# A change to a kernel

A Trainium2 kernel in raw Bass. Each change is traced through the code before it is run; then its result is given, and at the end why.

## The inputs

From the reference program:

~~~python
D_MODEL = 1024
BATCH = 1
SEQ = 256
DEPTH = 2
LRU_WIDTH = 512
LRU_BLOCKS = 8
LRU_BLOCK = LRU_WIDTH // LRU_BLOCKS
LRU_C = 8.0
CONV_WIDTH = 4
RWKV_HEADS = 8
RWKV_HEAD = 64
RWKV_WIDTH = RWKV_HEADS * RWKV_HEAD
W_LORA = 64
A_LORA = 64
G_LORA = 128
LN_X_EPS = 1e-5 * RWKV_HEAD
MLSTM_HEADS = 8
MLSTM_HEAD = 128
MLSTM_WIDTH = MLSTM_HEADS * MLSTM_HEAD
MLSTM_CHUNK = 128
D_FF = 2816
N_EXPERTS = 8
TOP_K = 2
EXPERT_BLOCK = 256
RMS_EPS = 1e-6
EVEN_IN = 2 * LRU_WIDTH + 3 * RWKV_WIDTH + W_LORA + A_LORA + G_LORA
ODD_IN = 2 * MLSTM_WIDTH + 2 * MLSTM_HEADS
kernel_name = 'hybrid_rglru_rwkv7_mlstm_moe'
~~~

The reference program's inputs, by name, type and shape:

~~~text
x: float32 [1, 256, 1024]
l0_norm_mix: float32 [1024]
l0_w_in: float32 [1024, 2816]
l0_conv_w: float32 [4, 512]
l0_conv_b: float32 [512]
l0_gate_a_w: float32 [8, 64, 64]
l0_gate_a_b: float32 [512]
l0_gate_x_w: float32 [8, 64, 64]
l0_gate_x_b: float32 [512]
l0_lru_lambda: float32 [512]
l0_shift_mu: float32 [1792]
l0_w0: float32 [512]
l0_w_up: float32 [64, 512]
l0_a0: float32 [512]
l0_a_up: float32 [64, 512]
l0_g_up: float32 [128, 512]
l0_k_k: float32 [512]
l0_k_a: float32 [512]
l0_r_k: float32 [8, 64]
l0_ln_x_w: float32 [512]
l0_ln_x_b: float32 [512]
l0_w_out: float32 [1024, 1024]
l0_norm_ffn: float32 [1024]
l0_ffn_w1: float32 [1024, 2816]
l0_ffn_w3: float32 [1024, 2816]
l0_ffn_w2: float32 [2816, 1024]
l1_norm_mix: float32 [1024]
l1_w_in: float32 [1024, 2064]
l1_conv_w: float32 [4, 1024]
l1_conv_b: float32 [1024]
l1_wq: float32 [8, 128, 128]
l1_wk: float32 [8, 128, 128]
l1_wv: float32 [8, 128, 128]
l1_ig_b: float32 [8]
l1_fg_b: float32 [8]
l1_mh_norm_w: float32 [1024]
l1_w_out: float32 [1024, 1024]
l1_norm_ffn: float32 [1024]
l1_router: float32 [1024, 8]
l1_moe_w1: float32 [8, 1024, 2816]
l1_moe_w3: float32 [8, 1024, 2816]
l1_moe_w2: float32 [8, 2816, 1024]
final_norm: float32 [1024]
~~~

## The kernel

This version passes the check below. Parts that the changes do not touch are left out, as marked.

~~~python
from contextlib import ExitStack
import numpy as np
import concourse.bass as bass
from concourse import mybir
ALU = mybir.AluOpType
ACT = mybir.ActivationFunctionType
AX = mybir.AxisListType
F32 = mybir.dt.float32
I32 = mybir.dt.int32
U32 = mybir.dt.uint32
U8 = mybir.dt.uint8
P = 128
T = 256
D = 1024
KD = D // P
CH = T // P
# ... lines 17 to 20 left out
E = 8
# ... lines 22 to 26 left out
SLOTS = 96
PASSES = -(-T // SLOTS)
HALF = F // 2
QN = HALF // 4
NB = QN // 32
STAGES = 2 * E
UNITS = STAGES * KD
# ... lines 34 to 40 stand in the diff
                  ("l0_gate_x_b", 4), ("l0_lru_lambda", 4), ("l0_shift_mu", 14), ("l0_w0", 4),
                  ("l0_a0", 4), ("l0_k_k", 4), ("l0_k_a", 4), ("l0_r_k", 4), ("l0_ln_x_w", 4),
                  ("l0_ln_x_b", 4), ("l0_norm_ffn", 8), ("l1_norm_mix", 8), ("l1_conv_w", 32),
                  ("l1_conv_b", 8), ("l1_mh_norm_w", 8), ("l1_norm_ffn", 8), ("moe_norm", 8)]:
    VECS[_name] = NV
    NV += _n
EPS, MEAN_D, ONES, BLK, IDENT, BLKM, SU, FLOOR, IOTA, ROWS = [2 * (i > 0) + P * (i - (i > 0)) for i in range(10)]
# ... lines 48 to 54 stand in the diff
    c = np.zeros((P, NCONST), np.float32)
    c[:, IDENT:IDENT + P] = s == t
    c[:, BLK:BLK + P] = s // HD == t // HD
    c[:, ONES:ONES + P] = 1.0
    c[:, MEAN_D:MEAN_D + P] = 1.0 / D
    c[:, BLKM:BLKM + P] = (s // HD == t // HD) / HD
    c[:, SU:SU + P] = s < t
# ... lines 62 to 67 stand in the diff
    c[:, TOK], c[:, TOK + 1] = p + 1, p + 1 + P
    c[:, QUARTER], c[:, SIDE] = p // 32, p // 64
# ... lines 70 to 85 left out
def hybrid_rglru_rwkv7_mlstm_moe(nc, A, out):
    ctx = ExitStack()
    with ctx:
        def sb(name, shape, dt=F32):
            return ctx.enter_context(nc.sbuf_tensor(name, shape, dt))
        def sem(name):
            return ctx.enter_context(nc.semaphore(name))
        REG = RS * D
        W = sb("W", [P, 3 * REG])
        RA, RB, RC = 0, REG, 2 * REG
# ... lines 96 to 98 left out
        S = sb("S", [P, SN])
        cf = sb("cf", [P, NCONST])
        lm = sb("lm", [P, 2 * L], U8)
        vec = sb("vec", [P, NV])
        misc = sb("misc", [P, 96])
        rs = sb("rs", [P, T])
        ps = ctx.enter_context(nc.psum_tensor("ps", [P, 8, 512], F32))
# ... lines 106 to 112 left out
        def con(at, rows=slice(0, P), n=P):
            return cf[rows, at:at + n]
        WIN_BLOCKS = [(20, 2), (12, 2), (14, 2), (8, 4), (0, 4), (16, 4), (4, 4)]
        win = []
        at = RA
# ... lines 118 to 126 left out
        at = 0
# ... lines 128 to 193 left out
        at = 0
# ... lines 195 to 213 left out
        at = 0
        xg = view(S, take(E * KD * SLOTS), "p (e k s) -> p e k s", e=E, k=KD, s=SLOTS)
# ... lines 216 to 218 left out
        hidT = view(S, at0, "p (b t n) -> p b t n", b=2, t=3, n=QN)
        OHg = view(S, at0, "p (e c s) -> p e c s", e=E, c=CH, s=P)
        SG = view(S, take(E * T), "p (e t) -> p e t", e=E, t=T)
        OH = view(S, take(CH * E * SLOTS), "p (c e s) -> p c e s", c=CH, e=E, s=SLOTS)
        xtok = xn[:, :, :].rearrange("p (c k) t -> p c (k t)", c=CH)
# ... lines 224 to 226 left out
        landed, turned = SG[:, 0:3, :].rearrange("p e t -> p (e t)"), SG[:, 3:6, :].rearrange("p e t -> p (e t)")
        yback = view(S, 0, "p (a c n) -> p a c n", a=2, c=CH, n=D)
        UN = 2 * 4 * QN
        w13 = [view(W, UN * i, "p (w q n) -> p w q n", w=2, q=4, n=QN) for i in range(USLOTS)]
        at1 = UN * USLOTS
        w2t = [W[:, at1 + D * i:at1 + D * (i + 1)] for i in range(DSLOTS)]
        at1 += D * DSLOTS
        ye = W[:, at1:at1 + D]
        rt = W[:, at1 + D:at1 + D + 128].rearrange("p (n e) -> p n e", n=16)
# ... lines 236 to 241 left out
        junk = hidT[:, :, :, :].rearrange("p b t n -> p (b t n)")[:, 0:2048].rearrange("p (c n) -> p c n", c=4)
        vrow, tok4 = misc[:, 0:24], misc[:, 24:48]
        v6, t6, t7 = misc[:, 48:56], misc[:, 56:64], misc[:, 64:72]
        zero = S[:, 11584:11584 + D]
        gb = sb("gb", [8, 2])
# ... lines 247 to 252 stand in the diff
        x_rows = nc.dram_tensor("x_rows", (T + 1, D), F32, kind="Internal").ap()
        in_x, in_con, in_late = sem("in_x"), sem("in_con"), sem("in_late")
        in_d = [sem(f"in_d{i}") for i in range(DSLOTS)]
        in_win = in_d[0:7]
        in_wo0 = sem("in_wo0")
        in_u = [sem(f"in_u{i}") for i in range(USLOTS)]
        in_w1, in_w3, in_w2 = in_u[0:3], in_u[3:6], in_u[6:9]
        U_BASE, D_BASE = 2, 1
        in_xm, in_z, in_qkv, in_wo1, in_rt, in_wrt = sem("in_xm"), sem("in_z"), sem("in_qkv"), sem("in_wo1"), sem("in_rt"), sem("in_wrt")
        stored = sem("stored")
        in_x2, in_win2, in_small0 = in_xm, in_z, in_wo1
        in_m, IM0 = in_con, 32
        dve_seq, act_seq, pool_seq = sem("dve_seq"), sem("act_seq"), sem("pool_seq")
        sq_done, mean_done, root_done, xn_done = sem("sq_done"), sem("mean_done"), sem("root_done"), sem("xn_done")
        zeroed, sum_done = sem("zeroed"), sem("sum_done")
        proj, part, mixed, lgact = sem("proj"), sem("part"), sem("mixed"), sem("lgact")
        omm_done, lora_act, kk_sq, kk_sum, kk_root, kk_ready = [sem(n) for n in
            ("omm_done", "lora_act", "kk_sq", "kk_sum", "kk_root", "kk_ready")]
        z_done, sg_done, am_done, a_done, g_done, g_out, cum_done, e_done = [sem(n) for n in
            ("z_done", "sg_done", "am_done", "a_done", "g_done", "g_out", "cum_done", "e_done")]
        lam_exp, sp4_done, lgelu = sem("lam_exp"), sem("sp4_done"), sem("lgelu")
        conv0, lgate, lgate_out, lth, lroot, y_lru = [sem(n) for n in
            ("conv0", "lgate", "lgate_out", "lth", "lroot", "y_lru")]
        ops_done, tr_done, tr_out, pair_done, pair_out, xt_init, m_raw, low_done, scaled = [sem(n) for n in
            ("ops_done", "tr_done", "tr_out", "pair_done", "pair_out", "xt_init", "m_raw", "low_done", "scaled")]
        bonus_out = sem("bonus_out")
        zmm, zcp, xmm, xcp = sem("zmm"), sem("zcp"), sem("xmm"), sem("xcp")
        nv_done, nv_out, u_done, u_out, st_done, st_out, y_done, y_out = [sem(n) for n in
            ("nv_done", "nv_out", "u_done", "u_out", "st_done", "st_out", "y_done", "y_out")]
        ln_mm, ln_c, ln_sq, ln_root, bonus_mm, y_rw = [sem(n) for n in
            ("ln_mm", "ln_c", "ln_sq", "ln_root", "bonus_mm", "y_rw")]
        wo_done, res_done = sem("wo_done"), sem("res_done")
        up_done, silu_done, hid_done, down_done = [sem(n) for n in ("up_done", "silu_done", "hid_done", "down_done")]
        xw_done, raw_out, down_fin = sem("xw_done"), sem("raw_out"), sem("down_fin")
        gt_done, p1, rows_in, row_m, rows_done, gtr_done, gtok_out = [sem(n) for n in
            ("gt_done", "p1", "rows_in", "row_m", "rows_done", "gtr_done", "gtok_out")]
        xm_out, z_out, conv1, xc_done, qkv_done, qk_out, kv_out = [sem(n) for n in
            ("xm_out", "z_out", "conv1", "xc_done", "qkv_done", "qk_out", "kv_out")]
        kq_done, dlog_done, exp_done, sT_done, nd_done, nd_out = [sem(n) for n in
            ("kq_done", "dlog_done", "exp_done", "sT_done", "nd_done", "nd_out")]
        rden_done, rms_done, yt_done, ytr_done, y1_done = [sem(n) for n in
            ("rden_done", "rms_done", "yt_done", "ytr_done", "y1_done")]
        wrt_done, parts_out, ms_out = sem("wrt_done"), sem("parts_out"), sem("ms_out")
        lg_done, tk_done, tk_out, rt_exp_in, rt_exp, sel_done, pos_done, pos_out, slots_done, flag_done = [sem(n) for n in
            ("lg_done", "tk_done", "tk_out", "rt_exp_in", "rt_exp", "sel_done", "pos_done", "pos_out", "slots_done", "flag_done")]
        count_done = sem("count_done")
        oh_done, ohg_done, sgt_done, sg_out = [sem(n) for n in ("oh_done", "ohg_done", "sgt_done", "sg_out")]
        m_u, m_silu, m_hid, m_ht, m_d, m_yout, m_sc, m_add, m_gather, m_xg = [sem(n) for n in
            ("m_u", "m_silu", "m_hid", "m_ht", "m_d", "m_yout", "m_sc", "m_add", "m_gather", "m_xg")]
        pool_io, g_in, y_sent = sem("pool_io"), sem("g_in"), sem("y_sent")
        pos_shifted, PS0 = flag_done, 1
        xs_done, XS0 = lam_exp, 1
        y_half, YH0 = xt_init, 1
# ... lines 306 to 308 left out
        xg_done, XG0 = omm_done, 3
        ADDS = 4
        def adds(n, e):
            return 0 if n == 0 else ADDS + (2 * E + 2) * (n - 1) + 2 * e
        def xgs(n):
# ... lines 314 to 319 stand in the diff
            if g == 0:
                return ()
            if g == 1:
                turns = {3: (0,), 5: (1,), 6: (2,), 7: (3, 4)}
            elif g % 2:
# ... lines 325 to 336 left out
        def half(i):
            return slice(HD * i, HD * i + HD)
        @block.sync
        def _(sp):
# ... lines 341 to 345 left out
            for b, (j0, n) in enumerate(WIN_BLOCKS):
                if b:
                    sp.dma_start(win[b], w[:, :, j0 * P:(j0 + n) * P]).then_inc(in_win[b], 16)
                if b == 1:
                    sp.dma_start(cf[:, ONES:], A["cf"][:, ONES:]).then_inc(in_late, 16)
# ... lines 351 to 378 left out
            sp.dma_start(wqkv, A["wqkv"].rearrange("p (a h n) -> p a h n", a=3, h=8)).then_inc(in_qkv, 16)
            sp.wait_ge(down_done, NF)
            sp.dma_start(wgt, A["wgt"].rearrange("p (k n) -> p k n", k=KD)).then_inc(in_rt, 16)
            sp.dma_start(wrt, A["wrt"].rearrange("p (k e) -> p k e", k=KD)).then_inc(in_wrt, 16)
# ... lines 383 to 385 left out
            for h in range(8):
                sp.dma_start(m_all[:, h, :], m_rows[h:h + 1, :].broadcast_to([P, T])).then_inc(in_m, 16)
            sp.wait_ge(p1, 4)
# ... lines 389 to 398 stand in the diff
                    load_u(n, u + USLOTS)
            def refill_up(n, g):
                for k in range(KD):
                    refill_unit(n, g * KD + k)
            def refill_down(n, pair):
                for v in (2 * pair + DSLOTS, 2 * pair + 1 + DSLOTS):
                    if v < TILES:
                        sp.wait_ge(m_d, NB * E * n + pair + 1)
                        load_d(n, v)
            def first_refills():
                for g in range(STAGES):
                    for k in range(KD):
                        refill_unit(0, g * KD + k)
                        if g * KD + k == LAST:
                            sp.wait_ge(m_u, LAST + 1)
                            sp.dma_start(wrow, A["wf"].broadcast_to([P, D])).then_inc(in_wf, 16)
# ... lines 415 to 435 left out
            load_u(0, 8)
            for v in range(DSLOTS):
# ... lines 438 to 443 stand in the diff
                for n in range(1, PASSES):
                    sp.wait_ge(m_u, UNITS * n)
                    for i in range(USLOTS):
                        load_u(n, i)
                    sp.wait_ge(m_d, NB * E * n)
                    for v in range(DSLOTS):
                        load_d(n, v)
                    refills(n)
                sp.wait_ge(m_u, UNITS * PASSES)
                sp.dma_start(wrow, A["wf"].broadcast_to([P, D])).then_inc(in_wf, 16)
            for c, i in ((0, 0), (0, 1), (1, 0), (1, 1)):
                sp.wait_ge(xn_done, 3 * KD + 4 + 2 * c + i + 1)
                sp.dma_start(out[c * P:(c + 1) * P, 512 * i:512 * (i + 1)], xtok[:, c, 512 * i:512 * (i + 1)]).then_inc(stored, 16)
            sp.wait_ge(stored, 16 * 4)
        @block.gpsimd
        def _(pool):
            n = [0]
            def step(ins):
                n[0] += 1
                ins.then_inc(pool_seq, 1)
                pool.wait_ge(pool_seq, n[0])
# ... lines 465 to 467 left out
            nc.gpsimd.tensor_copy(XX[:, :, :, :, :].rearrange("p q x j t -> p (q x j) t"),
                                  con(EYE, n=L).unsqueeze(1).broadcast_to([P, 32, L])).then_inc(xt_init, 1)
            pool.wait_ge(e_done, 2)
            pool.wait_ge(ops_done, 1)
            for src, dst in ((Bm, Bs), (Kt, Ks)):
                nc.gpsimd.tensor_tensor(dst.rearrange("p j (c t) -> p (j c) t", c=NC), src[:, :, :].rearrange("p j (c t) -> p (j c) t", c=NC),
                                        DSC.rearrange("p j c -> p (j c)").unsqueeze(2).broadcast_to([P, 4 * NC, L]), ALU.mult).then_inc(scaled, 1)
            pool.wait_ge(m_raw, 2)
            for lv in range(2, LV):
                nc.gpsimd.tensor_tensor(ML[:, lv - 1].rearrange("p q j t -> p (q j) t"), M[:, :, :, :].rearrange("p q j t -> p (q j) t"),
                                        con(LOW + (lv - 1) * L, n=L).unsqueeze(1).broadcast_to([P, 16, L]), ALU.mult).then_inc(low_done, 1)
# ... lines 479 to 482 left out
            for i in range(2 * CH):
                pool.dma_start(y_rows[1 + P * i:1 + P * (i + 1), :], zero).then_inc(pool_io, 16)
            pool.wait_ge(pool_io, 16 * 5)
            pool.wait_ge(res_done, 16)
# ... lines 487 to 495 stand in the diff
            for c in range(CH):
# ... lines 497 to 513 stand in the diff
        @block.tensor
        def _(pe):
            def mm(o, l, r, start, stop, **kw):
                return nc.tensor.matmul(o, l, r, start=start, stop=stop, **kw)
# ... lines 518 to 521 left out
            def drained(turn):
# ... lines 523 to 525 left out
                elif i in SHIFTED:
                    pe.wait_ge(mixed, 2 * SHIFTED.index(i) + 2)
                else:
                    pe.wait_ge(lgact, 2 * (5, 6, 9, 10).index(i) + 2)
            def project(turn):
# ... lines 531 to 534 left out
                if turn >= 4:
                    drained(turn - 4)
# ... lines 537 to 898 left out
            def tokens(i):
                for c in range(CH):
                    for k in range(4):
                        ins = nc.tensor.transpose(ps[:, 4 + 2 * i + c, k * P:(k + 1) * P], x[:, 4 * i + k, c * P:(c + 1) * P], con(IDENT))
                    ins.then_inc(tk_done, 1)
# ... lines 904 to 907 left out
            ins.then_inc(lg_done, 1)
            tokens(1)
            pe.wait_ge(sel_done, 1)
            mm(ps[:, 0, 16:24], con(SU), rt[:, 12, :], True, True)
            mm(ps[:, 0, 24:32], con(ONES), rt[:, 12, :], True, False)
            mm(ps[:, 0, 24:32], con(SU), rt[:, 13, :], False, True).then_inc(pos_done, 1)
            pe.wait_ge(tk_out, 1)
            mm(ps[:, 4, 0:8], con(ONES), rt[:, 12, :], True, False)
            mm(ps[:, 4, 0:8], con(ONES), rt[:, 13, :], False, True).then_inc(count_done, 1)
            def gather_first(j):
                if j == 0:
                    pe.wait_ge(oh_done, 1)
                    pe.wait_ge(tk_out, 4)
                if j >= 2:
# ... lines 922 to 929 stand in the diff
                pe.wait_ge(oh_done, 2 * n + (1 if i == 0 else 2))
                if n:
                    pe.wait_ge(xs_done, XS0 + CH)
                o, w = (e1 - e0) * SLOTS, KD * n * len(GATHERS)
                for k in range(KD):
                    if i == 0:
                        bank, at = k // 2, (k % 2) * o
                    else:
                        bank, at = 6 + k % 2, 0
                        if k >= 2:
                            pe.wait_ge(m_xg, xgs(n) + 4 + 8 * (i - 1) + k - 1)
                        elif i == 2:
                            pe.wait_ge(m_xg, xgs(n) + 12)
                        else:
                            pe.wait_ge(sg_out, sgs(n) + 3 + k)
                    for c in range(CH):
                        rows = xsc[:, c, :].rearrange("p (m k) -> p k m", k=KD)[:, k, :] if i else xsc[:, c, k * P:(k + 1) * P]
                        ins = mm(ps[:, bank, at:at + o], rows,
                                 OH[:, c, e0:e1, :].rearrange("p e s -> p (e s)"), c == 0, c == 1)
                    if i or k % 2:
                        ins.then_inc(m_gather, 1)
            def slot_rows():
                pe.wait_ge(oh_done, 2)
# ... lines 953 to 956 left out
            def scatter_matrices(n):
# ... lines 958 to 963 left out
                for i in range(4):
                    if i >= 2:
                        pe.wait_ge(sg_out, sgs(n) + i - 1)
                    for u in range(2):
                        for c in range(CH):
# ... lines 969 to 984 stand in the diff
            def up(n, g):
# ... lines 986 to 1005 stand in the diff
                                         w13[u % USLOTS][:, w, q, :], k == 0, k == KD - 1)
                    ins.then_inc(m_u, 1)
                    if n == 0 and g == 0 and k < 2:
                        gather_first(k + 2)
                    for e2, p in pairs_behind(g, k) if n == 0 else ():
# ... lines 1011 to 1024 stand in the diff
                    if turn == 2 and n == 0 and e < E - 1:
                        for u in range(2):
                            h, b = divmod(2 * p + u, NB)
                            v = 2 * NB * e + 2 * p + u
# ... lines 1029 to 1040 left out
                ins.then_inc(m_d, 1)
# ... lines 1042 to 1050 left out
            def experts(n):
# ... lines 1052 to 1057 left out
                pe.wait_ge(m_xg, xgs(n) + 20)
# ... lines 1059 to 1070 left out
                                scatter(n, e, p - 1)
                for c in range(CH):
                    scatter(n, E - 1, c)
# ... lines 1074 to 1079 stand in the diff
                for n in range(1, PASSES):
                    pe.wait_ge(m_add, adds(n, 0))
                    experts(n)
        @block.scalar
        def _(act):
            n = [0]
            def step(ins):
                n[0] += 1
                ins.then_inc(act_seq, 1)
                act.wait_ge(act_seq, n[0])
            A_ = nc.scalar.activation
            act.dma_start(vec[:, :], A["vecs"]).then_inc(in_con, 16)
            act.dma_start(cf[:, 0:ONES], A["cf"][:, 0:ONES]).then_inc(in_con, 16)
            act.dma_start(lm[:, :], A["lm"]).then_inc(in_late, 16)
            act.dma_start(gb[:, :], A["gb"]).then_inc(in_late, 16)
# ... lines 1095 to 1257 left out
            def tokens_out(i):
                for c in range(CH):
                    act.wait_ge(tk_done, 2 * i + c + 1)
                    A_(xtok[:, c, 512 * i:512 * (i + 1)], ps[:, 4 + 2 * i + c, :], ACT.Copy).then_inc(tk_out, 1)
            tokens_out(0)
            act.wait_ge(ms_out, 1)
            A_(rt[:, 6, 4:6], rt[:, 6, 4:6], ACT.Sqrt, bias=con(EPS, n=1)).then_inc(root_done, 1)
            tokens_out(1)
            def gathered(n, i):
                e0, e1 = GATHERS[i]
                for k in range(KD):
                    if i == 0:
                        act.wait_ge(m_gather, xgs(n) + k // 2 + 1)
                        src = ps[:, k // 2 if n else 6 + k // 2 % 2, (k % 2) * (e1 - e0) * SLOTS:(k % 2 + 1) * (e1 - e0) * SLOTS]
                    else:
                        act.wait_ge(m_gather, xgs(n) + 4 + 8 * (i - 1) + k + 1)
                        src = ps[:, 6 + k % 2, 0:(e1 - e0) * SLOTS]
                    ins = A_(xg[:, e0:e1, k, :], src.rearrange("p (e s) -> p e s", e=e1 - e0), ACT.Copy, scale=col("moe_norm" if i else "l1_norm_ffn", k))
                    if i or k % 2:
                        ins.then_inc(m_xg, 1)
            def scatter_matrices(n):
                for i in range(4):
                    act.wait_ge(sgt_done, sgs(n) + i + 1)
# ... lines 1281 to 1301 stand in the diff
                    if i or e == E - 1:
                        ins.then_inc(m_yout, 1)
            def experts(n):
                if n:
                    gathered(n, 0)
# ... lines 1307 to 1320 left out
            act.wait_ge(rt_exp_in, 1)
            A_(rt[:, 6, 0:2], rt[:, 6, 0:2], ACT.Exp).then_inc(rt_exp, 1)
# ... lines 1323 to 1327 left out
            act.wait_ge(flag_done, 1)
            over = act.value_load(flag[0:1, 0:1], min_val=0, max_val=1)
            experts(0)
            with act.If(over != 0):
# ... lines 1332 to 1339 stand in the diff
                act.wait_ge(xn_done, 3 * KD + 2 * c + i + 1)
                A_(junk[:, 2 * c + i, :], xtok[:, c, 512 * i:512 * (i + 1)], ACT.Square, accum_out=fsum[:, 2 * c + i:2 * c + i + 1]).then_inc(sq_done, 1)
# ... lines 1342 to 1345 left out
        def _(dve):
            V = nc.vector
            n = {}
            def step(ins, s=dve_seq):
                n[s.name] = n.get(s.name, 0) + 1
                ins.then_inc(s, 1)
                dve.wait_ge(s, n[s.name])
# ... lines 1353 to 1448 left out
            def pair(i):
                c2, kind = divmod(i, 3)
                dve.wait_ge(pair_done, i + 1)
                for par in range(2):
                    q, src = 2 * c2 + par, ps[:, 4 + 2 * (i % 2) + par, :]
# ... lines 1454 to 1673 left out
            iota8 = cf[:, IOTA:IOTA + 8]
# ... lines 1675 to 1687 left out
            V.tensor_copy(rt[:, 6, 4:6], ps[:, 1, 8:32:16]).then_inc(ms_out, 1)
# ... lines 1689 to 1691 left out
            dve.wait_ge(pos_done, 1)
            step(V.tensor_tensor(rt[:, 14:16, :], rt[:, 14:16, :], ps[:, 0, 16:32].rearrange("p (c e) -> p c e", c=CH), ALU.add))
            def gather_matrices(es, scaled):
                for e in es:
                    for c in range(CH):
                        if scaled:
                            ins = V.tensor_scalar(OH[:, c, e, :], con(IOTA, n=SLOTS), rt[:, 14 + c, e:e + 1], rt[:, 6, 4 + c:5 + c], ALU.is_equal, ALU.mult)
                        else:
                            ins = V.tensor_scalar(OH[:, c, e, :], con(IOTA, n=SLOTS), rt[:, 14 + c, e:e + 1], None, ALU.is_equal)
                ins.then_inc(oh_done, 1)
            def row_matrices(es):
                for e in es:
# ... lines 1704 to 1719 stand in the diff
            for c in range(CH):
                ins = V.tensor_scalar(rt[:, c, :], rt[:, c, :], con(TOK + c, n=1), None, ALU.add)
            step(ins)
            step(V.tensor_tensor(rt[:, 6, 0:2], rt[:, 2:4, 1], rt[:, 2:4, 0], ALU.subtract))
            step(V.tensor_tensor(rt[:, 6, 0:2], rt[:, 6, 0:2], rt[:, 6, 4:6], ALU.mult), rt_exp_in)
            dve.wait_ge(rt_exp, 1)
            step(V.tensor_scalar(rt[:, 7, 0:2], rt[:, 6, 0:2], 1.0, None, ALU.add))
            step(V.reciprocal(rt[:, 7, 0:2], rt[:, 7, 0:2]))
            step(V.tensor_tensor(rt[:, 7, 2:4], rt[:, 7, 0:2], rt[:, 6, 0:2], ALU.mult))
            for c in range(CH):
                V.tensor_scalar(rt[:, 8 + c, :], iota8, rt[:, 4 + c, 0:1], rt[:, 7, c:c + 1], ALU.is_equal, ALU.mult)
# ... lines 1731 to 1740 stand in the diff
                                con(PICK, n=32).unsqueeze(1).broadcast_to([P, 16, 32]), ALU.mult)
                step(V.tensor_tensor(rowsel[:, 16:24, :], ps[:, 7, 0:T].rearrange("p (b s) -> p b s", s=32),
                                     con(PICK, n=32).unsqueeze(1).broadcast_to([P, 8, 32]), ALU.mult))
                step(V.reduce_sum(vrow, rowsel, AX.X))
                step(V.tensor_scalar(tok4, vrow, T + 0.5, -float(T), ALU.is_gt, ALU.mult))
# ... lines 1746 to 1753 left out
                V.tensor_scalar(sidx[:, 0, :], t6, con(SIDE, n=1), None, ALU.add)
                V.tensor_scalar(sidx[:, 1, :], t7, con(QUARTER, n=1), None, ALU.add)
                dve.wait_ge(sgt_done, 1)
                dve.wait_ge(pool_io, 16 * 7)
# ... lines 1758 to 1768 stand in the diff
            def add_half(first, c, i, done):
                dve.wait_ge(m_sc, first + 2 * c + i + 1)
# ... lines 1771 to 1782 stand in the diff
                    V.tensor_tensor(hid, sil[:, i % 2, :], ps[:, 2 * t + 1, 0:QN], ALU.mult).then_inc(m_hid, 1)
                    dve.wait_ge(m_hid, i + 1)
                    if t == 0:
                        if g == 0:
                            dve.wait_ge(sgt_done, sgs(n + 1))
                        if g >= 2:
                            dve.wait_ge(m_d, NB * (E * n + e - 1) + (NB if h else 6))
                    V.transpose(hidT[:, h, t, :], hid).then_inc(m_ht, 1)
            def experts(n):
# ... lines 1792 to 1797 stand in the diff
                for e in range(E):
                    if e < E - 1:
# ... lines 1800 to 1806 left out
                    elif n == 0:
                        dve.wait_ge(pool_io, 16 * 11)
                        for a in range(2):
                            for c in range(CH):
                                ins = V.scalar_tensor_tensor(xtok[:, c, :], yback[:, a, c, :], rt[:, 7, 2 * a + c:2 * a + c + 1], xtok[:, c, :], ALU.mult, ALU.add)
                            step(ins)
                last_out(n)
            def added(n):
                for c, i in ((0, 0), (0, 1), (1, 0), (1, 1)):
                    add_half(adds(n, E - 1), c, i, m_add)
                dve.wait_ge(m_add, adds(n + 1, 0))
            dve.wait_ge(flag_done, 1)
            over = dve.value_load(flag[0:1, 0:1], min_val=0, max_val=1)
            experts(0)
            with dve.If(over != 0):
                dve.wait_ge(xs_done, XS0 + CH)
                for turn in range(1, PASSES):
# ... lines 1824 to 1832 stand in the diff
            def scaled(c, i):
                o = slice(512 * i, 512 * (i + 1))
                V.scalar_tensor_tensor(xtok[:, c, o], xtok[:, c, o], frec[:, c:c + 1], wrow[:, o], ALU.mult, ALU.mult).then_inc(xn_done, 1)
# ... lines 1836 to 1853 left out
def inputs_of(i):
# ... lines 1855 to 1859 left out
    for name, at in VECS.items():
# ... lines 1861 to 1890 left out
    w13 = np.stack([by_rows(a(name)) for name in ("l1_moe_w1", "l1_moe_w3")], 4)
    o["moe13"] = np.ascontiguousarray(w13).reshape(UNITS * P, 8 * QN)
    w2 = a("l1_moe_w2").reshape(E, 4, 2, NB, 32, D).transpose(0, 2, 3, 1, 4, 5)
    o["moe2"] = np.ascontiguousarray(w2).reshape(TILES * P, D)
    o["cf"], o["lm"] = constants()
    return o
# ... lines 1897 to 1903 stand in the diff
    hybrid_rglru_rwkv7_mlstm_moe(nc, A, out)
    r = run_bass_kernel_spmd(nc, [arrays], core_ids=[0])
    return np.ascontiguousarray(r.results[0]["out"]).reshape(1, T, D)
~~~

## The check

Each version is built for the chip and then run in the instruction-level simulator with its race detector on. The run must end, and the outputs must be finite and agree with the reference within bounds. A version can fail by a data race, a semaphore race, a deadlock, NaN or inf, wrong values, a read of memory that it has not written, or a refusal by the build. The simulator fills memory that was never written with NaN and refuses most reads of bytes that still belong to an earlier tile.

## Change 1, to the kernel above

~~~diff
--- before.py
+++ after.py
@@ -34,7 +34,10 @@
 TILES = STAGES * NB
 USLOTS = 9
 DSLOTS = 7
-GATHERS = ((0, 2), (2, 5), (5, 8))
+GATHERS = ((0, 1), (1, 4), (4, 8))
+SMALL = (1, 7)
+SMALL_CAP = 64
+ORDER = [7] + [SMALL.index(p) if p in SMALL else len(SMALL) + [q for q in range(1, E) if q not in SMALL].index(p) for p in range(1, E)]
 VECS = {}
 NV = 0
 for _name, _n in [("l0_norm_mix", 8), ("l0_conv_w", 16), ("l0_conv_b", 4), ("l0_gate_a_b", 4),
@@ -48,7 +51,9 @@
 MASKS, LOW, EYE = ROWS + P, ROWS + 2 * P, ROWS + 2 * P + (LV - 1) * L
 MEANS, PICK = EYE + L, EYE + L + 32
 TOK, QUARTER, SIDE, EVEN, ODD, SPARE6, SPARE7 = [PICK + 32 + i for i in (0, 2, 3, 4, 5, 6, 7)]
-NCONST = PICK + 40
+RANKS, FIRST_KEY, SHORT, CAPS = [PICK + 40 + E * i for i in range(4)]
+ROWS_LAST = PICK + 40 + 4 * E
+NCONST = ROWS_LAST + P
 YROWS = 2 * T + 1 + P // 4 + P // 2
 def constants():
     s, t = np.arange(P)[:, None], np.arange(P)[None, :]
@@ -62,6 +67,11 @@
     c[:, FLOOR:FLOOR + P] = np.where(s <= t, 0.0, 1000.0)
     c[:, IOTA:IOTA + P] = t
     c[:, ROWS:ROWS + P] = np.concatenate([np.arange(32), np.arange(64, 96), np.arange(32, 64), np.arange(32, 64)])
+    c[:, ROWS_LAST:ROWS_LAST + P] = np.concatenate([np.arange(32), np.arange(64, 96), np.arange(32), np.arange(64, 96)])
+    c[:, RANKS:RANKS + E] = ORDER
+    c[:, FIRST_KEY:FIRST_KEY + E] = [100000.0] + list(range(1, E))
+    c[:, SHORT:SHORT + E] = [32.0 * (p in SMALL) for p in range(E)]
+    c[:, CAPS:CAPS + E] = [SMALL_CAP if p in SMALL else SLOTS for p in range(E)]
     c[:, MEANS + 8] = 1.0 / D
     c[:, PICK:PICK + 32] = s % 32 == np.arange(32)[None, :]
     p = np.arange(P)
@@ -247,6 +257,13 @@
         idx = sb("idx", [P, CH, 8], U32)
         flag = sb("flag", [1, 1], I32)
         gidx = sb("gidx", [P, 24], U32)
+        chosen_expert = sb("chosen_expert", [1, E], I32)
+        srt = hidT[:, :, :, :].rearrange("p b t n -> p (b t n)")
+        old4, new4 = [srt[:, i:i + 32].rearrange("p (a e) -> p a e", a=4) for i in (0, 32)]
+        key, rank, place = [srt[:, i:i + 8] for i in (64, 72, 80)]
+        less, perm = [srt[:, i:i + 64].rearrange("p (a e) -> p a e", a=8) for i in (96, 160)]
+        moved = srt[:, 256:512].rearrange("p (a b e) -> p a b e", a=4, b=8)
+        chosen = srt[:, 512:544].rearrange("p (c k e) -> p c k e", c=CH, k=2)
         sidx = idx
         y_rows = nc.dram_tensor("y_rows", (YROWS, D), F32, kind="Internal").ap()
         m_rows = nc.dram_tensor("m_rows", (8, T), F32, kind="Internal").ap()
@@ -314,6 +331,16 @@
             return 0 if n == 0 else 20 * n - 16
         def sgs(n):
             return 0 if n == 0 else 4 * n - 3
+        def tiles(n, g):
+            return (0, 2) if n == 0 and g // 2 in SMALL else (0, 1, 2)
+        def hids(n, g):
+            return sum(len(tiles(m, i)) for m in range(n) for i in range(STAGES)) + sum(len(tiles(n, i)) for i in range(g))
+        def yts(n):
+            return 0 if n == 0 else (E + 1) * n - 1
+        def gins(e):
+            return sum(16 * len(tiles(0, 2 * i)) for i in range(1, e + 1))
+        def sents(e):
+            return sum(16 if i in SMALL else 32 for i in range(e))
         SQ = {"mix0": 0, "ffn0": 1, "mix1": 2, "ffn1": 3, "final": 4}
         def pairs_behind(g, k):
             e, turns = (g - 1) // 2, {}
@@ -389,10 +416,17 @@
             sp.dma_start(wo1, A["l1_w_out"].rearrange("(k p) n -> p k n", p=P)).then_inc(in_wo1, 16)
             u13 = A["moe13"].rearrange("(u p) n -> u p n", p=P)
             u2 = A["moe2"].rearrange("(u p) n -> u p n", p=P)
+            m13 = A["moe13"].rearrange("(e i p) n -> e i p n", e=E, p=P)
+            m2 = A["moe2"].rearrange("(e i p) n -> e i p n", e=E, p=P)
+            expert = {}
             def load_u(n, u):
-                sp.dma_start(w13[(UNITS * n + u) % USLOTS], u13[u].rearrange("p (w q n) -> p w q n", w=2, q=4)).then_inc(in_u[(UNITS * n + u) % USLOTS], 16)
+                p, i = divmod(u, 2 * KD)
+                src = m13[bass.ds(expert[p], 1), i].rearrange("e p n -> (e p) n") if p else u13[u]
+                sp.dma_start(w13[(UNITS * n + u) % USLOTS], src.rearrange("p (w q n) -> p w q n", w=2, q=4)).then_inc(in_u[(UNITS * n + u) % USLOTS], 16)
             def load_d(n, v):
-                sp.dma_start(w2t[(TILES * n + v) % DSLOTS], u2[v]).then_inc(in_d[(TILES * n + v) % DSLOTS], 16)
+                p, i = divmod(v, 2 * NB)
+                src = m2[bass.ds(expert[p], 1), i].rearrange("e p n -> (e p) n") if p else u2[v]
+                sp.dma_start(w2t[(TILES * n + v) % DSLOTS], src).then_inc(in_d[(TILES * n + v) % DSLOTS], 16)
             def refill_unit(n, u):
                 if u + USLOTS < UNITS:
                     sp.wait_ge(m_u, UNITS * n + u + 1)
@@ -438,6 +472,8 @@
                 load_d(0, v)
             sp.wait_ge(flag_done, 1)
             over = sp.value_load(flag[0:1, 0:1], min_val=0, max_val=1)
+            for p in range(1, E):
+                expert[p] = sp.value_load(chosen_expert[0:1, p:p + 1], min_val=1, max_val=E - 1)
             first_refills()
             with sp.If(over != 0):
                 sp.wait_ge(in_wf, WF0 + 16)
@@ -487,9 +523,9 @@
             nc.gpsimd.memset(xmp[:, :, 0:3], 0.0).then_inc(zeroed, 1)
             nc.gpsimd.memset(vx[:, :, :, P:P + 1], 1.0).then_inc(zeroed, 1)
             def gather(e):
-                if e > 2:
-                    pool.wait_ge(xg_done, XG0 + e - 2)
-                for b in range(3):
+                if e > 1:
+                    pool.wait_ge(xg_done, XG0 + e - 1)
+                for b in tiles(0, 2 * e):
                     nc.gpsimd.indirect_dma_start(landed[:, T * b:T * (b + 1)], None, x_rows.rearrange("r (i n) -> (r i) n", i=4),
                                                  bass.IndirectOffsetOnAxis(ap=gidx[:, 3 * e + b:3 * e + b + 1], axis=0)).then_inc(g_in, 16)
             pool.wait_ge(xs_done, XS0 + CH)
@@ -497,17 +533,18 @@
                 pool.dma_start(x_rows[1 + P * c:1 + P * (c + 1), :], xmv[:, c, :]).then_inc(pool_io, 16)
             pool.wait_ge(pool_io, 16 * 7)
             pool.wait_ge(ix_done, IX0 + 1)
-            for e in range(2, 4):
+            for e in range(1, 3):
                 gather(e)
             for e in range(E - 1):
                 pool.wait_ge(m_yout, e + 1)
                 nc.gpsimd.indirect_dma_start(y_rows.rearrange("r (h n) -> (r h) n", h=2), bass.IndirectOffsetOnAxis(ap=sidx[:, 0, e:e + 1], axis=0),
                                              ye[:, 0:512], None).then_inc(y_sent, 16)
-                nc.gpsimd.indirect_dma_start(y_rows.rearrange("r (h n) -> (r h) n", h=4), bass.IndirectOffsetOnAxis(ap=sidx[:, 1, e:e + 1], axis=0),
-                                             ye[:, 512:768], None).then_inc(y_sent, 16)
-                if e + 4 < E:
-                    gather(e + 4)
-            pool.wait_ge(y_sent, 32 * (E - 1))
+                if e not in SMALL:
+                    nc.gpsimd.indirect_dma_start(y_rows.rearrange("r (h n) -> (r h) n", h=4), bass.IndirectOffsetOnAxis(ap=sidx[:, 1, e:e + 1], axis=0),
+                                                 ye[:, 512:768], None).then_inc(y_sent, 16)
+                if e + 3 < E:
+                    gather(e + 3)
+            pool.wait_ge(y_sent, sents(E - 1))
             for a in range(2):
                 for c in range(CH):
                     pool.dma_start(yback[:, a, c, :], y_rows[1 + T * a + P * c:1 + T * a + P * (c + 1), :]).then_inc(pool_io, 16)
@@ -922,8 +959,8 @@
                     pe.wait_ge(m_xg, j - 1)
                 for k in (2 * j, 2 * j + 1):
                     for c in range(CH):
-                        ins = mm(ps[:, 6 + j % 2, (k % 2) * 2 * SLOTS:(k % 2 + 1) * 2 * SLOTS],
-                                 xtok[:, c, k * P:(k + 1) * P], OH[:, c, 0:2, :].rearrange("p e s -> p (e s)"), c == 0, c == 1)
+                        ins = mm(ps[:, 6 + j % 2, (k % 2) * SLOTS:(k % 2 + 1) * SLOTS],
+                                 xtok[:, c, k * P:(k + 1) * P], OH[:, c, 0, :], c == 0, c == 1)
                 ins.then_inc(m_gather, 1)
             def gather(n, i):
                 e0, e1 = GATHERS[i]
@@ -969,16 +1006,24 @@
                             ins = nc.tensor.transpose(ps[:, 6 + i % 2, u * T + c * P:u * T + (c + 1) * P], OHg[:, 2 * i + u, c, :], con(IDENT))
                     ins.then_inc(sgt_done, 1)
             def scatter(n, e, c):
+                if n == 0:
+                    if c == 0:
+                        pe.wait_ge(m_hid, hids(0, STAGES))
+                        pe.wait_ge(m_yout, E)
+                        pe.wait_ge(y_half, YH0 + 1)
+                    for i in range(2):
+                        h = half(i)
+                        mm(ps[:, 2 * c + i, :], SG[h, e, c * P:(c + 1) * P], ye[h, 0:512], True, True).then_inc(m_sc, 1)
+                    return
                 if e == E - 1:
-                    if n or adds(n, e):
-                        pe.wait_ge(m_add, adds(n, e))
+                    pe.wait_ge(m_add, adds(n, e))
                 elif c == 0:
-                    pe.wait_ge(m_yout, (E + 1) * n + e + 1)
-                pe.wait_ge(m_hid, 3 * (STAGES * n + min(2 * e + 3, STAGES - 1)) + 1 + c)
+                    pe.wait_ge(m_yout, yts(n) + e + 1)
+                pe.wait_ge(m_hid, hids(n, min(2 * e + 3, STAGES - 1)) + 1 + c)
                 for i in range(2):
                     if e == E - 1 and c == 0:
-                        pe.wait_ge(m_yout, (E + 1) * n + e + i + 1)
-                        pe.wait_ge(y_half, YH0 + 2 * n + i + 1)
+                        pe.wait_ge(m_yout, yts(n) + e + i + 1)
+                        pe.wait_ge(y_half, YH0 + 2 * n + i)
                     ins = mm(ps[:, 2 * c + i, :], SG[:, e, c * P:(c + 1) * P], ye[:, 512 * i:512 * (i + 1)], True, True)
                     if i or e == E - 1:
                         ins.then_inc(m_sc, 1)
@@ -986,20 +1031,19 @@
                 e = g // 2
                 if g >= 4 and g % 2 == 0 and n:
                     pe.wait_ge(m_add, adds(n, e - 1))
-                if n == 0 and g == 0:
-                    pe.wait_ge(flag_done, 1)
-                if n == 0 and g >= 4 and g % 2 == 0:
-                    pe.wait_ge(xg_done, XG0 + e - 1)
-                if n and g in (0, 4, 10):
-                    pe.wait_ge(m_xg, xgs(n) + {0: 4, 4: 12, 10: 20}[g])
+                if n == 0 and g >= 2 and g % 2 == 0:
+                    pe.wait_ge(xg_done, XG0 + e)
+                if n and g in (0, 2, 8):
+                    pe.wait_ge(m_xg, xgs(n) + {0: 4, 2: 12, 8: 20}[g])
+                before = (n, g - 1) if g else (n - 1, STAGES - 1)
                 for k in range(KD):
                     u = UNITS * n + g * KD + k
                     pe.wait_ge(in_u[u % USLOTS], 16 * (U_BASE + u // USLOTS + 1))
                     if n == 0 and g == 0:
                         pe.wait_ge(m_xg, k // 2 + 1)
-                    for t in range(3):
+                    for t in tiles(n, g):
                         if k == 0 and (n or g):
-                            pe.wait_ge(m_hid, 3 * (STAGES * n + g) - 2 + t)
+                            pe.wait_ge(m_hid, hids(*before) + (tiles(*before).index(t) + 1 if t in tiles(*before) else 0))
                         for w in range(2):
                             for q in range(4):
                                 ins = mm(ps[32 * q:32 * q + 32, 2 * t + w, 0:QN], xg[:, e, k, 32 * t:32 * t + 32],
@@ -1011,14 +1055,15 @@
                         down(0, e2, p)
             def down(n, e, p):
                 if p == 0:
-                    pe.wait_ge(m_ht, 3 * (STAGES * n + 2 * e + 1))
-                    pe.wait_ge(m_yout, (E + 1) * n + e)
+                    pe.wait_ge(m_ht, hids(n, 2 * e + 1))
+                    if n or e:
+                        pe.wait_ge(m_yout, yts(n) + e)
                     if n == 0 and e == 0:
                         pe.wait_ge(ix_done, IX0 + 1)
                         pe.wait_ge(sg_out, 1)
                 if p == 5:
-                    pe.wait_ge(m_ht, 3 * (STAGES * n + 2 * e + 2))
-                for turn in range(3):
+                    pe.wait_ge(m_ht, hids(n, 2 * e + 2))
+                for turn in range(2 if n == 0 and e in SMALL else 3):
                     if turn < 2:
                         v = TILES * n + 2 * NB * e + 2 * p + turn
                         pe.wait_ge(in_d[v % DSLOTS], 16 * (D_BASE + v // DSLOTS + 1))
@@ -1074,6 +1119,7 @@
             gather_first(0)
             gather_first(1)
             up(0, 0)
+            pe.wait_ge(flag_done, 1)
             over = pe.value_load(flag[0:1, 0:1], min_val=0, max_val=1)
             first_experts()
             with pe.If(over != 0):
@@ -1281,21 +1327,25 @@
                     A_(SG[:, 2 * i:2 * i + 2, :].rearrange("p e t -> p (e t)"), ps[:, 6 + i % 2, :], ACT.Copy).then_inc(sg_out, 1)
             def gate(n, g):
                 act.wait_ge(m_u, KD * (STAGES * n + g + 1))
-                for t in range(3):
-                    i = 3 * (STAGES * n + g) + t
+                for j, t in enumerate(tiles(n, g)):
+                    i = hids(n, g) + j
                     if i >= 2:
                         act.wait_ge(m_hid, i - 1)
                     A_(sil[:, i % 2, :], ps[:, 2 * t, 0:QN], ACT.Silu).then_inc(m_silu, 1)
             def expert_out(n, e):
                 act.wait_ge(m_d, NB * (E * n + e + 1))
-                if n == 0 and e:
-                    act.wait_ge(y_sent, 32 * e)
-                if n == 0 and e < E - 1:
-                    A_(ye[:, 0:512], ps[:, 6, :], ACT.Copy)
-                    A_(ye[:, 512:768], ps[:, 7, 0:T], ACT.Copy).then_inc(m_yout, 1)
+                if n == 0:
+                    if e:
+                        act.wait_ge(y_sent, sents(e))
+                    if e == E - 1:
+                        A_(ye[:, 0:256], ps[:, 6, 0:256], ACT.Copy).then_inc(m_yout, 1)
+                    elif e in SMALL:
+                        A_(ye[:, 0:512], ps[:, 6, :], ACT.Copy).then_inc(m_yout, 1)
+                    else:
+                        A_(ye[:, 0:512], ps[:, 6, :], ACT.Copy)
+                        A_(ye[:, 512:768], ps[:, 7, 0:T], ACT.Copy).then_inc(m_yout, 1)
                     return
-                if n:
-                    act.wait_ge(m_sc, adds(n, e))
+                act.wait_ge(m_sc, adds(n, e))
                 for i in range(2):
                     for b2 in range(1 if e == E - 1 else 2):
                         ins = A_(ye[64 * b2:64 * b2 + 64, 512 * i:512 * (i + 1)], ps[64 * i:64 * i + 64, 6 + b2, :], ACT.Copy)
@@ -1332,8 +1382,8 @@
                 for turn in range(1, PASSES):
                     expert_out(turn - 1, E - 1)
                     experts(turn)
-                act.wait_ge(m_d, NB * E * PASSES)
-                act.wait_ge(m_sc, adds(PASSES - 1, E - 1))
+                expert_out(PASSES - 1, E - 1)
+                act.wait_ge(m_sc, adds(PASSES, 0))
             A_(misc[:, 86:87], con(EPS, n=1), ACT.Sqrt)
             expert_out(0, E - 1)
             for c, i in ((0, 0), (0, 1), (1, 0), (1, 1)):
@@ -1704,16 +1754,42 @@
                     for c in range(CH):
                         ins = V.tensor_scalar(OH[:, c, e, :], con(IOTA, n=SLOTS), rt[:, 14 + c, e:e + 1], rt[:, c, e:e + 1], ALU.is_equal, ALU.mult)
                 return ins
-            def scatter_rows(es):
+            def scatter_rows(es, order):
                 for e in es:
                     for c in range(CH):
-                        ins = V.tensor_scalar(OHg[:, e, c, :], con(ROWS), rt[:, 14 + c, e:e + 1], rt[:, 8 + c, e:e + 1], ALU.is_equal, ALU.mult)
+                        ins = V.tensor_scalar(OHg[:, e, c, :], con(order), rt[:, 14 + c, e:e + 1], rt[:, 8 + c, e:e + 1], ALU.is_equal, ALU.mult)
                 ins.then_inc(ohg_done, 1)
-            gather_matrices(range(0, 2), True)
+            gather_matrices(range(0, 1), True)
+            def across(v):
+                return v.unsqueeze(1).broadcast_to([P, E, E])
+            V.tensor_copy(old4[:, 0:2, :], rt[:, 14:16, :])
+            V.tensor_copy(old4[:, 3, :], iota8)
             dve.wait_ge(count_done, 1)
-            step(V.reduce_max(rt[:, 6, 2:3], ps[:, 4, 0:8], AX.X))
-            step(V.tensor_scalar(rt[:, 6, 3:4], rt[:, 6, 2:3], float(SLOTS), None, ALU.is_gt))
+            V.tensor_copy(old4[:, 2, :], ps[:, 4, 0:8])
+            step(V.scalar_tensor_tensor(key, ps[:, 4, 0:8], float(E), con(FIRST_KEY, n=E), ALU.mult, ALU.add))
+            step(V.tensor_tensor(less, across(key), key.unsqueeze(2).broadcast_to([P, E, E]), ALU.is_lt))
+            step(V.reduce_sum(rank, less, AX.X))
+            step(V.tensor_tensor(perm, across(rank), con(RANKS, n=E).unsqueeze(2).broadcast_to([P, E, E]), ALU.is_equal))
+            V.tensor_tensor(less, perm.rearrange("p a e -> p e a"), across(iota8), ALU.mult)
+            for a in range(4):
+                ins = V.tensor_tensor(moved[:, a], perm, across(old4[:, a, :]), ALU.mult)
+            step(ins)
+            V.reduce_sum(place, less, AX.X)
+            step(V.reduce_sum(new4, moved, AX.X))
+            V.tensor_copy(chosen_expert[0:1, :], new4[0:1, 3, :])
+            step(V.tensor_tensor(new4[:, 2, :], new4[:, 2, :], con(CAPS, n=E), ALU.subtract))
+            step(V.reduce_max(rt[:, 6, 2:3], new4[:, 2, :], AX.X))
+            step(V.tensor_scalar(rt[:, 6, 3:4], rt[:, 6, 2:3], 0.0, None, ALU.is_gt))
             V.tensor_copy(flag[0:1, 0:1], rt[0:1, 6, 3:4]).then_inc(flag_done, 1)
+            step(V.tensor_scalar(old4[:, 0:2, :], new4[:, 0:2, :], 31.5, None, ALU.is_gt))
+            step(V.tensor_tensor(old4[:, 0:2, :], old4[:, 0:2, :], con(SHORT, n=E).unsqueeze(1).broadcast_to([P, CH, E]), ALU.mult))
+            step(V.tensor_tensor(rt[:, 14:16, :], new4[:, 0:2, :], old4[:, 0:2, :], ALU.add))
+            for c in range(CH):
+                for k in range(2):
+                    ins = V.tensor_scalar(chosen[:, c, k, :], iota8, rt[:, 4 + c, k:k + 1], None, ALU.is_equal)
+            step(ins)
+            step(V.tensor_tensor(chosen, chosen, place.unsqueeze(1).unsqueeze(1).broadcast_to([P, CH, 2, E]), ALU.mult))
+            step(V.reduce_sum(rt[:, 4:6, 0:2], chosen, AX.X))
             for c in range(CH):
                 ins = V.tensor_scalar(rt[:, c, :], iota8, rt[:, 4 + c, 1:2], float(T), ALU.is_equal, ALU.mult)
             step(ins)
@@ -1731,10 +1807,10 @@
                 ins = V.tensor_scalar(rt[:, 10 + c, :], iota8, rt[:, 4 + c, 1:2], rt[:, 7, 2 + c:3 + c], ALU.is_equal, ALU.mult)
             step(ins)
             step(V.tensor_tensor(rt[:, 8:10, :], rt[:, 8:10, :], rt[:, 10:12, :], ALU.add))
-            scatter_rows(range(E - 1, E))
-            row_matrices(range(2, E))
+            scatter_rows(range(E - 1, E), ROWS_LAST)
+            row_matrices(range(1, E))
             dve.wait_ge(m_gather, 4)
-            row_matrices(range(0, 2)).then_inc(oh_done, 1)
+            row_matrices(range(0, 1)).then_inc(oh_done, 1)
             def slots():
                 dve.wait_ge(rr_done, RR0 + 1)
                 V.tensor_tensor(rowsel[:, 0:16, :], ps[:, 6, :].rearrange("p (b s) -> p b s", s=32),
@@ -1758,11 +1834,15 @@
                 V.tensor_copy(SG[:, E - 1, :], ps[:, 7, T:2 * T]).then_inc(sg_out, 1)
                 V.tensor_scalar(gidx[:, :], tok4, 4.0, con(QUARTER, n=1), ALU.mult, ALU.add).then_inc(ix_done, 1)
             def gathered(e):
-                dve.wait_ge(g_in, 48 * (e - 1))
-                step(V.transpose(turned, landed))
+                dve.wait_ge(g_in, gins(e))
+                for b in tiles(0, 2 * e):
+                    ins = V.transpose(turned[:, T * b:T * (b + 1)], landed[:, T * b:T * (b + 1)])
+                step(ins)
                 w0 = VECS["moe_norm"]
-                V.tensor_tensor(xg[:, e, :, :].rearrange("p k (b s) -> p b k s", b=3), turned.rearrange("p (b k s) -> p b k s", b=3, k=KD),
-                                vec[:, w0:w0 + KD].unsqueeze(1).unsqueeze(3).broadcast_to([P, 3, KD, 32]), ALU.mult).then_inc(xg_done, 1)
+                for b in tiles(0, 2 * e):
+                    ins = V.tensor_tensor(xg[:, e, :, 32 * b:32 * b + 32], turned[:, T * b:T * (b + 1)].rearrange("p (k s) -> p k s", k=KD),
+                                          vec[:, w0:w0 + KD].unsqueeze(2).broadcast_to([P, KD, 32]), ALU.mult)
+                ins.then_inc(xg_done, 1)
             def add(n, e, c):
                 dve.wait_ge(m_sc, adds(n, e) + c + 1)
                 V.tensor_tensor(xtok[:, c, :], xtok[:, c, :], ps[:, 2 * c:2 * c + 2, :].rearrange("p b n -> p (b n)"), ALU.add).then_inc(m_add, 1)
@@ -1771,12 +1851,15 @@
                 return V.tensor_tensor(xtok[:, c, 512 * i:512 * (i + 1)], xtok[:, c, 512 * i:512 * (i + 1)], ps[:, 2 * c + i, :], ALU.add).then_inc(done, 1)
             def last_out(n):
                 dve.wait_ge(m_d, NB * E * (n + 1))
+                if n == 0:
+                    V.tensor_copy(ye[:, 256:512], ps[:, 6, 256:512]).then_inc(y_half, 1)
+                    return
                 for i in range(2):
                     V.tensor_copy(ye[64:128, 512 * i:512 * (i + 1)], ps[64 * i:64 * i + 64, 7, :]).then_inc(y_half, 1)
             def hidden(n, g):
                 e, h = divmod(g, 2)
-                for t in range(3):
-                    i = 3 * (STAGES * n + g) + t
+                for j, t in enumerate(tiles(n, g)):
+                    i = hids(n, g) + j
                     dve.wait_ge(m_silu, i + 1)
                     if i:
                         dve.wait_ge(m_ht, i)
@@ -1792,6 +1875,8 @@
                 hidden(n, 0)
                 if n == 0:
                     slots()
+                if n == 0:
+                    gathered(1)
                 hidden(n, 1)
                 if n == 0:
                     gathered(2)
@@ -1824,9 +1909,9 @@
                     added(turn - 1)
                     V.tensor_scalar(rt[:, 14:16, :], rt[:, 14:16, :], -float(SLOTS), None, ALU.add).then_inc(pos_shifted, 1)
                     dve.wait_ge(pos_shifted, PS0 + turn)
-                    gather_matrices(range(0, 2), False)
-                    gather_matrices(range(2, E), False)
-                    scatter_rows(range(E))
+                    gather_matrices(range(0, 1), False)
+                    gather_matrices(range(1, E), False)
+                    scatter_rows(range(E), ROWS)
                     experts(turn)
                 dve.wait_ge(m_sc, adds(PASSES, 0))
                 dve.wait_ge(in_wf, WF0 + 32)
@@ -1897,7 +1982,7 @@
 def kernel(**inputs):
     import concourse.bacc as bacc
     from concourse.bass_utils import run_bass_kernel_spmd
-    nc = bacc.Bacc("TRN2", target_bir_lowering=False, num_devices=1)
+    nc = bacc.Bacc("TRN2", target_bir_lowering=False, num_devices=1, dynamic_dma_scratch_size=8192)
     arrays = {f"in_{k}": v for k, v in inputs_of(inputs).items()}
     A = {k[3:]: nc.dram_tensor(k, v.shape, mybir.dt.from_np(v.dtype), kind="ExternalInput").ap() for k, v in arrays.items()}
     out = nc.dram_tensor("out", (T, D), F32, kind="ExternalOutput").ap()
~~~

### Trace

1. Hunks in order.
- `GATHERS` becomes (0,1),(1,4),(4,8). `SMALL`, `SMALL_CAP` and `ORDER` are new.
- `cf` gains RANKS, FIRST_KEY, SHORT, CAPS and ROWS_LAST (160 columns, 640 bytes a partition).
- New `chosen_expert` [1,8] int32, and `srt` views on hidT columns 0..543.
- New counters `tiles`, `hids`, `yts`, `gins`, `sents`.
- Sync: loads go through `expert[p]` registers.
- Pool: gathers start at e=1; a small expert sends one scatter.
- Tensor: `gather_first` handles expert 0 only. `scatter(0)` is split into two halves of K=64. `up` loses its `flag_done` wait. `down` takes two turns for small experts.
- Scalar: `gate` and `expert_out` use the new counts; the last expert reads bank 6 columns 0..255.
- Vector: a sort, new `gathered`, and `last_out` for pass 0 reads bank 6 columns 256..511.
- Builder: `dynamic_dma_scratch_size=8192`.

2. Sort algebra. `less[a,e]` is key[e] < key[a], so `rank[a]` counts the smaller keys. Keys are 8*count + e, hence distinct; expert 0 gets 100000 and rank 7. ORDER is [7,0,2,3,4,5,6,1], so positions 1 and 7 get the two smallest counts and position 0 keeps expert 0. `place[e]` sums a*perm[a,e], which is the position. Views: old4 0..31, new4 32..63, key 64..71, rank 72..79, place 80..87, less 96..159, perm 160..223, moved 256..511, chosen 512..543. They are disjoint. Each dependent read follows a `step`, and the unstepped writes before it sit on the same in-order Vector queue. Does `srt` hit OHg, which shares at0? Pass 0 writes only OHg[7], columns 1792..2047. No overlap.

3. Does Sync read `chosen_expert` early? Its copy comes before `V.tensor_copy(flag...).then_inc(flag_done, 1)` on the same queue, and Sync waits `flag_done` first. The values for p>=1 are 1..7, matching min_val and max_val. Closed.

4. Pool gathers. gather(1) is free, and gather(2) waits XG0+1, which gathered(1) raises. In the loop, e=0 issues gather(3) and e=4 issues gather(7). `gins(1)`=32, `gins(2)`=80, `gins(7)`=32+5*48+32=304. Each next gather is behind the previous `xg_done`, so only one fill of `landed` is in flight. `up` for g=2 waits XG0+1, for g=14 XG0+7. The calls `gathered(3..7)` stand in lines left out. For a small expert xg columns 64..95 are not written, and `tiles` skips t=2 in `up`. Closed.

5. Hidden counts. A pass 0 has 16*3 - 4 = 44 tiles. At g=4, t=2, the previous stage has tiles (0,1), so the wait is hids(0,3), meaning everything through g=2. Banks 4 and 5 were last used at g=1. Closed. `yts`: pass 0 gives 8 increments of `m_yout`, later passes 9, so yts(1)=8 and yts(2)=17. `y_half` gives one in pass 0 and two after: pass 1 waits YH0+2 and YH0+3. These agree.

6. The removed wait. `up(0,0)` had `pe.wait_ge(flag_done, 1)` before its first matmul. tiles(0,0) is (0,1,2), so at k=0, t=2, w=0 it writes `ps[32 * q:32 * q + 32, 4, 0:352]`. Vector reads `ps[:, 4, 0:8]` twice: in the copy to old4[:,2] and in the `key` instruction, both after `oh_done` has been raised by `gather_matrices(range(0, 1), True)`. What now orders the matmul behind those reads? The waits left are `in_u` (a load), `m_xg` (Scalar copies of banks 6 and 7) and, in `gather_first`, `oh_done` 1 and `tk_out` 4. None comes from Vector after the reads. The one possible cover is Scalar: if `gathered(0, 0)` is issued after `act.wait_ge(rt_exp_in, 1)`, `m_xg` follows the reads. That call is in lines left out, so this one is possible, not proven.

7. The last expert's output. On Scalar, pass 0, e=7:
`A_(ye[:, 0:256], ps[:, 6, 0:256], ACT.Copy).then_inc(m_yout, 1)`
On Vector:
`V.tensor_copy(ye[:, 256:512], ps[:, 6, 256:512]).then_inc(y_half, 1)`
Both are on all 128 partitions of bank 6. The old code split differently: Scalar took bank 6 (b2 in range(1)), Vector took `ps[64 * i:64 * i + 64, 7, :]`. So the two engines were on different banks before and share one bank now.

8. Is there an order between the two reads? Scalar waits `m_d` >= 11*8=88 and `y_sent` >= sents(7) = 16 + 6*32 = 208. Vector waits `pool_io` 16*11 for the yback loads, then `m_d` 88. Pool issues yback after `y_sent` 208, so Vector's wait shares ancestors with Scalar's but neither waits on the other: Scalar's copy does not wait for `y_half`, and Vector's does not wait for `m_yout` 8. PE's `scatter(0, 7, 0)` waits for both, after the fact. Scalar may run anywhere relative to Vector. On the not-overflowing path Scalar first does one `A_(misc[:, 86:87], ...)`, which orders nothing.

9. Does it matter that both are reads at disjoint columns? The Trainium skill (PSUM) states that two engines may not be on one bank and 32-partition quadrant at once, that ScalarE-read with VectorE-read is included, and that disjoint columns of the bank still collide. Separate quadrants would be safe, but here every quadrant is shared. Vector's `ye` write and Scalar's `ye` write are disjoint, so SBUF itself is not the fault. The overlap is in PSUM bank 6.

10. Remaining places. `scatter` for n=0 uses `SG[h, e, ...]` and `ye[h, 0:512]`, both starting at partition 0 or 64, K=64: legal, and all 128 rows of ye[:,0:512] are written by the two copies. ROWS_LAST maps slots 0..31, 64..95 in both halves, and SHORT moves small positions 32..63 to 64..95, so they agree. The sort's `place` values replace rt[:,4:6,0:2] before `rt[:, 8 + c]` is built, so the weights land on the permuted expert. `sents(e)` matches the skipped second scatter for e=1. The `flag_done` wait before PE's `value_load` is present.

11. Weighing. The counters, sort and indices close. Two unordered PSUM pairs are left: bank 4 at `up(0, 0)` against the count reads, met first but dependent on an unseen call; and bank 6 read by Scalar and Vector with no semaphore between them, visible in full. Both are the same class. The forecast is a data race, in the form of a PSUM bank conflict, with some chance that the hidden order and the detector's treatment of two reads let the version through.

Verdict before the run: it fails with a data race (chance of passing: 24 in 100).

### Result

The version failed with a data race.

~~~text
PsumBankConflict: PSUM bank conflict (core 0): PE WRITE(ps) and the earlier DVE READ(ps) both use PSUM bank 4, partitions 0-31, and nothing orders them: the earlier instruction is DVE instruction #458 and engine PE is only synchronized with DVE instructions through #454.
Prior Instruction I-21160 : DVE TensorScalarPtr out=[dt.float32@S_set+7264:[[12900, 128], [1, 8]]] in=[dt.float32@ps_set+2048:[[4096, 128], [1, 8]], 8, dt.float32@cf_set+1746:[[1898, 128], [1, 8]]] op0=AluOpType.mult reverse0=False op1=AluOpType.add reverse1=False apply_transpose=False is_tensor_scalar_addr=False is_scalar_tensor_tensor=True is_tensor_tensor_scan=False negate_second_output=False  update:S[dve_seq]++1
Current Instruction I-5483 :  PE Matmult out=[dt.float32@ps_set+2048:[[4096, 32], [1, 352]]] in=[dt.float32@W_set:[[33792, 128], [1, 352]], dt.float32@S_set+64:[[12900, 128], [1, 32]]] start_tensor_calc=True stop_tensor_calc=False tile_size=(128, 32) tile_position=(0, 0) 
~~~

## Trying a fix

Step 6 found it: the prior DVE #458 is the `key` instruction reading bank 4; PE's matmul is `up(0, 0)` at `t=2`, synchronized only through #454. A wait must precede bank 4's first write. Steps 7 to 9's bank 6 pair needs separate quadrants.

~~~diff
--- before.py
+++ after.py
@@ -1043,4 +1043,6 @@
                         pe.wait_ge(m_xg, k // 2 + 1)
                     for t in tiles(n, g):
+                        if n == 0 and g == 0 and k == 0 and t == 2:
+                            pe.wait_ge(flag_done, 1)
                         if k == 0 and (n or g):
                             pe.wait_ge(m_hid, hids(*before) + (tiles(*before).index(t) + 1 if t in tiles(*before) else 0))
@@ -1339,5 +1341,5 @@
                         act.wait_ge(y_sent, sents(e))
                     if e == E - 1:
-                        A_(ye[:, 0:256], ps[:, 6, 0:256], ACT.Copy).then_inc(m_yout, 1)
+                        A_(ye[0:64, 0:512], ps[0:64, 6, :], ACT.Copy).then_inc(m_yout, 1)
                     elif e in SMALL:
                         A_(ye[:, 0:512], ps[:, 6, :], ACT.Copy).then_inc(m_yout, 1)
@@ -1853,5 +1855,5 @@
                 dve.wait_ge(m_d, NB * E * (n + 1))
                 if n == 0:
-                    V.tensor_copy(ye[:, 256:512], ps[:, 6, 256:512]).then_inc(y_half, 1)
+                    V.tensor_copy(ye[64:128, 0:512], ps[64:128, 6, :]).then_inc(y_half, 1)
                     return
                 for i in range(2):
~~~

`flag_done` is raised after both count reads on the Vector queue, and its chain needs only `count_done`, issued earlier by PE, so no cycle arises. Banks 0 to 3 may still be written first. The two final copies now use different quadrants, cover the same `ye` area and keep their counts. No semaphore is added. The remaining risk is a later fault in unseen lines, or in the register-addressed loads, that the first one hid. Chance of passing: 77 in 100.

The patched version passed the check.

The run confirms that a wait before the first write of bank 4 by `up(0, 0)` ends this fault; it was not run on a chip. The patch adds more order than needed: `flag_done` also waits for the sort, so tile 2 of `up(0, 0)` at `k=0`, and all after it, loses the overlap with it. A semaphore increment on the `key` instruction itself, awaited at the same place, should be enough; that was not run. The bank 6 split was not tested alone.

## Why change 1 failed

The deciding rule is the PSUM page's in the Trainium skill: two engines may not be on one bank and quadrant at once. Before the change, `flag_done`, raised after the count read, protected these lines. By that page, a real overlap raises `PSUM_COLLISION` and the reads mostly return wrong data, here the counts that sort the experts. Whether they overlap in time on a chip is not run.

The trace in hindsight. Step 6 decided it. It called the cover "possible, not proven" because `gathered(0, 0)` stands in left-out lines; the message settles that no such cover existed.

Steps 4 and 5 misread `tiles`, which gives a small expert (0, 2). The columns of `xg` not written are 32..63, and t=1 is the tile skipped. At g=4 the tile missing from the stage before is t=1, whose banks 2 and 3 were last used at g=1; banks 4 and 5 were used at g=3. The counts of both steps still hold. Step 4 also rested on the left-out calls `gathered(3..7)`.

Steps 7 to 9 found a second unordered pair, both engines reading bank 6 at the last expert. No message names it. The patched version gives each engine its own quadrants there, partitions 0..63 and 64..127; no run shows whether the check would have refused the pair.

To carry over. When a wait is removed from before a matmul or moved past it, list every PSUM read or write by another engine that the wait used to cover, including those added before its increment. For each one in a bank and quadrant that the matmul writes, find an order that remains, direct or through other engines.
